# A change to a kernel

A Trainium2 kernel in Tile for eight cores. Each change is traced through the code before it is run; then its result is given, and at the end why.

## The inputs

From the reference program:

~~~python
D_MODEL = 1024
BATCH = 1
SEQ = 256
DEPTH = 2
HEAD_DIM = 64
CONV_CH = 256
CONV_WIDTH = 31
DSA_HEADS = 6
MOBA_HEADS = 6
DSA_W = DSA_HEADS * HEAD_DIM
MOBA_W = MOBA_HEADS * HEAD_DIM
MIX_W = CONV_CH + DSA_W + MOBA_W
IDX_HEADS = 4
IDX_DIM = 32
DSA_TOPK = 256
DSA_Q_BLOCK = 128
MOBA_BLOCK = 256
MOBA_TOPK = 3
MOBA_Q_BLOCK = 16
ROPE_THETA = 500000.0
ROPE_FRACTION = 4
N_EXPERTS = 16
N_EXPERT_GROUPS = 4
EXPERTS_PER_GROUP = N_EXPERTS // N_EXPERT_GROUPS
TOP_K = 2
D_EXPERT = 256
EPS = 1e-6
IN_SPLITS = (CONV_CH, CONV_CH, DSA_W, HEAD_DIM, HEAD_DIM, IDX_HEADS * IDX_DIM, IDX_DIM, IDX_HEADS, MOBA_W, MOBA_W, MOBA_W)
IN_W = 2 * CONV_CH + DSA_W + 2 * HEAD_DIM + IDX_HEADS * IDX_DIM + IDX_DIM + IDX_HEADS + 3 * MOBA_W
kernel_name = 'hybrid_conv_dsa_moba_moe_block'
F32 = jnp.float32
_drawn_inputs = setup_float32
def setup_float32(seed: int = 0) -> dict:
    key = jax.random.key(0)
    ks = jax.random.split(key, 18)
    def nrm(k, shape, s):
        return jax.random.normal(k, shape, F32) * s
    return {
        'x': nrm(ks[0], (BATCH, SEQ, D_MODEL), 1.0),
        'c': nrm(ks[1], (BATCH, D_MODEL), 1.0),
        'w_ada': nrm(ks[2], (DEPTH, D_MODEL, 6 * D_MODEL), 0.5 * D_MODEL ** -0.5),
        'b_ada': nrm(ks[3], (DEPTH, 6 * D_MODEL), 0.02),
        'g_mix': 1.0 + nrm(ks[4], (DEPTH, D_MODEL), 0.02),
        'w_in': nrm(ks[5], (DEPTH, D_MODEL, IN_W), D_MODEL ** -0.5),
        'w_dw': nrm(ks[6], (DEPTH, CONV_WIDTH, CONV_CH), CONV_WIDTH ** -0.5),
        'b_dw': nrm(ks[7], (DEPTH, CONV_CH), 0.02),
        'ln_conv_g': 1.0 + nrm(ks[8], (DEPTH, CONV_CH), 0.02),
        'ln_conv_b': nrm(ks[9], (DEPTH, CONV_CH), 0.02),
        'w_o': nrm(ks[10], (DEPTH, MIX_W, D_MODEL), MIX_W ** -0.5),
        'g_ffn': 1.0 + nrm(ks[11], (DEPTH, D_MODEL), 0.02),
        'w_router': nrm(ks[12], (D_MODEL, N_EXPERTS), D_MODEL ** -0.5),
        'b_router': nrm(ks[13], (N_EXPERTS,), 0.01),
        'w_gate': nrm(ks[14], (DEPTH, N_EXPERTS, D_MODEL, D_EXPERT), D_MODEL ** -0.5),
        'w_up': nrm(ks[15], (DEPTH, N_EXPERTS, D_MODEL, D_EXPERT), D_MODEL ** -0.5),
        'w_down': nrm(ks[16], (DEPTH, N_EXPERTS, D_EXPERT, D_MODEL), D_EXPERT ** -0.5),
        'g_final': 1.0 + nrm(ks[17], (D_MODEL,), 0.02),
    }
def setup_float32(seed=0):
    import zlib
    import numpy as np
    out = dict(_drawn_inputs(seed))
    spreads = {}
    factors = {'b_dw': 2.899, 'ln_conv_g': 2.867, 'ln_conv_b': 4.159, 'g_final': 2.876}
    for name, (base, spread) in spreads.items():
        noise = np.random.default_rng([zlib.crc32(name.encode()), seed]).standard_normal(out[name].shape)
        drawn = base * np.exp(spread * noise) if base else spread * noise
        out[name] = __import__('jax').numpy.asarray(drawn.astype(out[name].dtype))
    for name, factor in factors.items():
        out[name] = (out[name] * factor).astype(out[name].dtype)
    return out
def setup_inputs():
    return {k: jnp.asarray(v).astype(jnp.bfloat16) for k, v in setup_float32(0).items()}
~~~

## The kernel

This version passes the check below. Parts that the changes do not touch are left out, as marked.

~~~python
import math
import ml_dtypes
import numpy as np
import concourse.bass as bass
from concourse import mybir
BF = mybir.dt.bfloat16
F32 = mybir.dt.float32
ALU = mybir.AluOpType
ACT = mybir.ActivationFunctionType
AX = mybir.AxisListType
GROUP = [list(range(8))]
NEG = -1.0e30
# ... lines 13 to 16 left out
def _consts():
    bf = ml_dtypes.bfloat16
    ident = np.eye(128, dtype=np.float32)
    def rot(dim, reps):
# ... lines 21 to 32 left out
        c[:half] = np.cos(ang)
        c[half:r] = np.cos(ang)
        s[:half] = np.sin(ang)
        s[half:r] = np.sin(ang)
        return m, np.tile(c, (reps, 1)), np.tile(s, (reps, 1))
    r64, c64, s64 = rot(64, 2)
    r32, c32, s32 = rot(32, 4)
    q = np.arange(256)
    causal = np.where(q[None, :] <= q[:, None], 0.0, NEG)
    mats = np.concatenate([ident, r64, r32, causal[0:128, 0:128]], axis=1).astype(bf)
    id4 = np.tile(np.eye(32, dtype=np.float32), (4, 1))
    tabs = np.concatenate([c32, s32, c64, s64, id4], axis=1).astype(bf)
    core = np.zeros((8, 128, 640), np.float32)
    for r in range(8):
        t = slice(32 * r, 32 * r + 32)
        core[r, :, 0:32] = c32[:, t]
        core[r, :, 32:64] = s32[:, t]
        for i in range(2):
            k = slice(128 * i, 128 * i + 128)
            core[r, 32 * i:32 * i + 32, 64:192] = np.where(causal[t, k] < 0, NEG, -(2.0 ** -100) * q[None, k])
            for j in range(3):
                core[r, 32 * i:32 * i + 32, 192 + 96 * i + 32 * j:224 + 96 * i + 32 * j] = np.eye(32)
# ... lines 55 to 60 left out
def _body(tc, ins, outs):
    nc = tc.nc
    V, S, G, P, D = nc.vector, nc.scalar, nc.gpsimd, nc.tensor, nc.sync
    out = outs[0]
    mats_np, tabs_np, core_np = _consts()
# ... lines 66 to 71 stand in the diff
    tok0 = pid * 32
    with (
        tc.sbuf_pool(name="const", bufs=1) as cp,
        tc.sbuf_pool(name="wts", bufs=2) as wp,
        tc.sbuf_pool(name="wts1", bufs=1) as wq,
        tc.sbuf_pool(name="act", bufs=1) as ap,
        tc.psum_pool(name="ps", bufs=8) as pp,
    ):
        def ps(shape, dt=F32):
            return pp.tile(shape, dt, name="ps", tag="ps")
# ... lines 82 to 96 stand in the diff
        ada_src = [ins["w_ada"][l].rearrange("(p j) c -> p j c", p=128) for l in range(2)]
        ada0a = cp.tile([128, 8, 256], BF, name="ada0a")
        mats = cp.tile([128, 512], BF, name="mats")
        S.dma_start(out=mats[:], in_=mats_d[:])
        ident, r64, r32, diag = (mats[:, 128 * i:128 * i + 128] for i in range(4))
        for a in range(2):
            D.dma_start(out=xt[:, a], in_=ins["x"][0, 128 * a:128 * a + 128, :])
        D.dma_start(out=ada0a[:], in_=ada_src[0][:, :, bass.ds(pid * 256, 256)])
        xo = cp.tile([32, 1024], BF, name="xo")
        D.dma_start(out=xo[:], in_=ins["x"][0, bass.ds(tok0, 32), :])
        bada = cp.tile([96, 128], BF, name="bada")
        S.dma_start(out=bada[:], in_=ins["b_ada"][:].rearrange("l (r c) -> (l r) c", c=128))
        gv = cp.tile([40, 128], BF, name="gv")
        G.dma_start(out=gv[0:16], in_=ins["g_mix"][:].rearrange("l (r c) -> (l r) c", c=128))
        G.dma_start(out=gv[16:32], in_=ins["g_ffn"][:].rearrange("l (r c) -> (l r) c", c=128))
        G.dma_start(out=gv[32:40], in_=ins["g_final"][:].rearrange("(r c) -> r c", c=128))
        lnv = cp.tile([128, 2, 2, 2], BF, name="lnv")
        for i, n in enumerate(("ln_conv_g", "ln_conv_b")):
            G.dma_start(out=lnv[:, i], in_=ins[n][:].rearrange("l (p a) -> p l a", a=2))
        wr = cp.tile([128, 8, 16], BF, name="wr")
        G.dma_start(out=wr[:], in_=ins["w_router"][:].rearrange("(k p) e -> p k e", p=128))
        brt = cp.tile([32, 16], BF, name="brt")
        G.dma_start(out=brt[:], in_=ins["b_router"][:].rearrange("(o e) -> o e", o=1).to_broadcast([32, 16]))
        tabs = cp.tile([128, 1056], BF, name="tabs")
        core = cp.tile([128, 640], BF, name="core")
        negc = core[0:64, 64:192]
        rep3 = core[0:64, 192:384].rearrange("p (s m) -> p s m", s=2)
        gsel = core[0:16, 384:640].rearrange("p (i m) -> p i m", i=2)
        wdw = cp.tile([31, 2, 32], BF, name="wdw")
        bdw = cp.tile([32, 2], BF, name="bdw")
        W = [{}, {}]
        adab = [None, None]
        def load_sh(l):
            w = W[l]
# ... lines 131 to 147 stand in the diff
            G.tensor_copy(w["hd"][:, :, 4], w["sh"][:, :, 64:128])
        def load_cv(l):
            w = W[l]
            src = ins["w_in"][l].rearrange("(k p) c -> p k c", p=128)
# ... lines 152 to 162 stand in the diff
            D.dma_start(out=t[:], in_=ada_src[l][:, :, bass.ds(pid * n + (0 if l else 2048), n)])
            adab[l] = t
        def load_wo(l, part):
            w = W[l]
            wo = ins["w_o"][l]
            if part == 0:
                w["oc"] = wq.tile([128, 2, 1024], BF, name="woc")
# ... lines 170 to 177 left out
        def load_ex(l, *parts):
            w = W[l]
            for e, n in [((0, "gate"), (0, "up"), (1, "gate"), (1, "up"), (0, "down"), (1, "down"))[i] for i in parts]:
                k = 2 if n == "down" else 8
                t = wp.tile([128, k, 2048 // k], BF, name=f"w{n}{e}")
                D.dma_start(out=t[:], in_=ins["w_" + n][l, e].rearrange("(k p) c -> p k c", p=128))
                w[n, e] = t
        ones = cp.tile([128, 128], BF, name="ones")
        V.memset(ones[:], 1.0)
        cm = cp.tile([128, 128], BF, name="cm")
        G.memset(cm[:], -1.0 / 256)
        epst = cp.tile([128, 1], F32, name="epst")
        V.memset(epst[:], 1e-6)
        onef = cp.tile([128, 1], F32, name="onef")
# ... lines 192 to 198 left out
        c41 = cp.tile([128, 1], F32, name="c41")
        G.memset(c41[:], 41.0)
        bconv = cp.tile([128, 288], BF, name="bconv")
# ... lines 202 to 204 left out
        def silu_c():
            S.activation(out=ce[:], in_=cvec[:], func=ACT.Exp, scale=-1.0)
            V.tensor_scalar_add(ce[:], ce[:], 1.0)
            V.reciprocal(ce[:], ce[:])
            V.tensor_mul(cact[:], ce[:], cvec[:])
        def gemv(w, nt, name):
            p = ps([128, nt])
            for v in range(nt):
                for j in range(8):
                    P.matmul(p[:, v:v + 1], lhsT=w[:, j, 128 * v:128 * v + 128], rhs=cact[:, j:j + 1], start=(j == 0), stop=(j == 7))
            return p
        def gemv_out(p, nt, name):
            mine = cp.tile([128, nt], F32, name="mm" + name)
            S.copy(out=mine[:], in_=p[:])
            return mine
        def gather(mine, nt, name):
            ev = cp.tile([128, 8, nt], F32, name="me" + name)
            with tc.collective(replica_groups=GROUP, shared_outs=[ev[:]], sems=1) as cc:
                (r,) = cc.sems
                n, g = bcast(cc, ev[:], mine[:], r, repeat="R p f -> S p R f")
                cc.wait_inc(r, n, acquire=[ev[:]])
            return ev[:].rearrange("p r f -> p (r f)").rearrange("p (v k) -> p v k", k=8), g
        def tr(src, rows, cols, name, dt=F32):
            p = ps([cols, rows], BF)
            P.transpose(p[:], src, ident[0:rows, 0:rows])
            t = cp.tile([cols, rows], dt, name=name)
            V.tensor_copy(t[:], p[:])
            return t
        ssq = cp.tile([128, 2], F32, name="ssq")
# ... lines 234 to 243 stand in the diff
            V.tensor_scalar_mul(xt[:, a], xt[:, a], sas[a])
        def norm_x(a):
            px = [ps([128, 4, 128], BF) for _ in range(2)]
            for k in range(8):
                P.transpose(px[k // 4][:, k % 4], xt[:, a, k * 128:k * 128 + 128], ident)
            S.copy(out=xnT[:, 0:4, a * 128:a * 128 + 128], in_=px[0][:])
            V.tensor_copy(xnT[:, 4:8, a * 128:a * 128 + 128], px[1][:])
        wz = cp.tile([128, 256], BF, name="wz")
        G.memset(wz[:], 0.0)
        def warm(src, n):
# ... lines 254 to 280 stand in the diff
        bT = badaT[:].rearrange("p (l v k) -> p l v k", l=2, v=6)
        V.tensor_add(modl[0][:, 0:2], eva, bT[:, 0, 0:2])
        def scale_vec(l, sc, gi, name):
            a = cp.tile([128, 8], F32, name=name)
            V.scalar_tensor_tensor(out=a[:], in0=modl[l][:, sc], scalar=1.0, in1=gT[:, gi * 8:gi * 8 + 8], op0=ALU.add, op1=ALU.mult)
# ... lines 286 to 290 left out
        NP = (6, 2)
        HV = (slice(0, 6), slice(6, 8))
        def norm(x, A, sh, name, warmth=0, V=V, mid=None, halves=(0, 1)):
            sq = ap.tile([128, 8, 32], BF, name="nsq")
            xa = ap.tile([128, 8, 32], F32, name="nxa")
            p = ps([128, 32])
            for i in halves:
                S.activation(out=sq[:, HV[i]], in_=x[:, HV[i]], func=ACT.Square)
                V.tensor_tensor(out=xa[:, HV[i]], in0=x[:, HV[i]], in1=bc_half(A, i), op=ALU.mult)
                for k in range(8)[HV[i]]:
                    P.matmul(p[:], lhsT=ones[:], rhs=sq[:, k], start=(k == 0), stop=(k == 7))
            warm(wz[:], warmth)
            if mid:
                mid()
            rs = ap.tile([128, 32], F32, name="nrs")
            S.activation(out=rs[:], in_=p[:], func=ACT.Ln, scale=1.0 / 1024, bias=epst[:])
            S.activation(out=rs[:], in_=rs[:], func=ACT.Exp, scale=-0.5)
            h = [ap.tile([128, NP[i], 32], BF, name=f"{name}{i}") for i in range(2)]
            for i in range(2):
                nc.vector.tensor_tensor(out=xa[:, HV[i]], in0=xa[:, HV[i]], in1=rs[:].unsqueeze(1).to_broadcast([128, NP[i], 32]), op=ALU.mult)
                nc.vector.tensor_tensor(out=h[i][:], in0=xa[:, HV[i]], in1=bc_half(sh, i), op=ALU.add)
            return h
        A1s = [scale_vec(0, 1, 0, "A10"), None]
        A2s = [None, None]
        dg = []
        misc = {}
        def setup_late():
            lnT = cp.tile([128, 8], F32, name="lnT")
            lnf = lnv[:].rearrange("p n l a -> p (n l a)")
            S.copy(out=lnT[:, 0:8], in_=lnf)
            misc["lnT"] = lnT
            bdwf = cp.tile([32, 2], F32, name="bdwf")
            G.tensor_copy(bdwf[:], bdw[:])
            misc["bdwf"] = bdwf
        def make_dg(l):
            wdw4 = cp.tile([31, 4, 32], BF, name=f"wdw4{l}")
            p = ps([128, 31])
            G.tensor_copy(wdw4[:], wdw[:, l].unsqueeze(1).to_broadcast([31, 4, 32]))
            P.matmul(p[:], lhsT=wdw4[:].rearrange("p a b -> p (a b)"), rhs=ident[0:31, 0:31], start=True, stop=True)
            w4 = cp.tile([128, 32], F32, name=f"w4{l}")
            G.memset(w4[:], 0.0)
            S.copy(out=w4[:, 0:31], in_=p[:])
            d = cp.tile([128, 8, 32], BF, name=f"dg{l}")
            dg.append(d)
            return d, w4
        def fill_dg(d, w4, js):
            for j in js:
                r = slice(32 * j, 32 * j + 32)
                G.tensor_tensor(out=d[r], in0=tabs[r, 1024:1056].unsqueeze(1).to_broadcast([32, 8, 32]),
                                in1=w4[r].rearrange("p (i j) -> p i j", j=4)[:, :, j:j + 1].to_broadcast([32, 8, 32]), op=ALU.mult)
        for l in range(2):
            w = W[l]
            mod = modl[l]
            H = [ap.tile([128, 8, NP[i], 32], BF, name=f"H{i}") for i in range(2)]
            def make_H(ks, eng):
                for k in ks:
                    dst = H[k // 6][:, :, k % 6, :]
                    srcx = xnT[:, k].rearrange("p (r t) -> p r t", t=32)
                    if eng is S:
                        S.activation(out=dst, in_=srcx, func=ACT.Identity, scale=A1s[0][:, k:k + 1], bias=mod[:, 0, k:k + 1])
# ... lines 351 to 360 stand in the diff
            if l == 0:
                evb = cp.tile([128, 8, 4], F32, name="meb")
            blk = tc.collective(replica_groups=GROUP, shared_outs=[t[:] for t in ([dqr, ycr, ymr] + (H if l else [evb]))], sems=5)
            cc = blk.__enter__()
# ... lines 365 to 380 left out
            def own_rope(prq):
                a1 = ap.tile([128, 32], F32, name="iq1")
                V.tensor_tensor(out=a1[:], in0=piq[:], in1=core[:, 0:32], op=ALU.mult)
                a2 = ap.tile([128, 32], F32, name="iq2")
                V.tensor_tensor(out=a2[:], in0=prq[:], in1=core[:, 32:64], op=ALU.mult)
                V.tensor_tensor(out=iq[:], in0=a1[:], in1=a2[:], op=ALU.add)
            if l:
                for i in range(2):
# ... lines 389 to 409 stand in the diff
                    S.activation(out=ge[:], in_=pc[1][:], func=ACT.Relu, bias=c41[:])
                    S.activation(out=ge[:], in_=ge[:], func=ACT.Exp, scale=-1.0, bias=c41[:])
                elif step == 1:
                    S.activation(out=ge[:], in_=ge[:], func=ACT.Ln, bias=onef[:])
                else:
                    S.activation(out=ge[:], in_=ge[:], func=ACT.Exp, scale=-1.0)
            pq = [ps([128, 256]) for _ in range(2)]
            rawq = ap.tile([128, 2, 256], BF, name="qkraw")
            def qk_proj(i):
                for k in range(8):
                    P.matmul(pq[i][:], lhsT=w["hd"][:, k, 2 * i:2 * i + 2, :].rearrange("p a b -> p (a b)"), rhs=H[k // 6][:, :, k % 6, :], start=(k == 0), stop=(k == 7))
            def qk_evac(i):
                if i:
                    S.copy(out=rawq[:, 1], in_=pq[1][:])
                else:
                    S.mul(rawq[:, 0], pq[0][:], 0.125)
            if l:
                conv_proj(1, range(4))
            else:
                warm(wz[:], 2)
            ikc = ap.tile([128, 256], BF, name="ikc")
            iks = ap.tile([128, 256], BF, name="iks")
            V.tensor_tensor(out=iks[:], in0=pik[:], in1=tabs[:, 256:512], op=ALU.mult)
            V.tensor_tensor(out=ikc[:], in0=pik[:], in1=tabs[:, 0:256], op=ALU.mult)
            prk = ps([128, 256])
            if l:
# ... lines 436 to 450 stand in the diff
                r = slice(32 * h, 32 * h + 32)
                pl = ps([64, 128])
                for i in range(2):
                    P.matmul(pl[32 * i:32 * i + 32], lhsT=iq[r], rhs=ik[r, 128 * i:128 * i + 128], start=True, stop=True, tile_position=(32 * h, 32 * i))
                if h == 3:
                    V.tensor_scalar(out=sc2[:], in0=pl[:], scalar1=0.0, scalar2=wi[:, 3:4], op0=ALU.max, op1=ALU.mult)
# ... lines 457 to 496 left out
            qk = ap.tile([128, 2, 256], BF, name="qk")
            pv = ps([128, 256])
            def qk_rot(i):
                P.matmul(prq[i][:], lhsT=r64, rhs=q2[:, i], start=True, stop=False)
                P.matmul(prq[i][:], lhsT=ident, rhs=q1[:, i], start=False, stop=True)
            def v_proj(ks):
# ... lines 503 to 510 stand in the diff
                qk_evac(1)
                conv_proj(1, range(8))
            else:
# ... lines 514 to 516 left out
                conv_gate(1)
                qk_proj(1)
# ... lines 519 to 526 stand in the diff
            if l == 0:
# ... lines 528 to 531 left out
            for i in range(2):
                qk_rot(i)
                S.copy(out=qk[:, i], in_=prq[i][:])
            if l == 0:
                conv_gate(1)
                conv_gate(2)
            v_proj(range(4))
            lnT, bdwf = misc["lnT"], misc["bdwf"]
            av = ap.tile([128, 256], BF, name="av")
            def shift(js, eng):
                for j in js:
                    r = slice(32 * j, 32 * j + 32)
                    if eng is S:
                        S.copy(out=bconv[r, 30 - j:286 - j], in_=av[r])
                    else:
                        eng.tensor_copy(bconv[r, 30 - j:286 - j], av[r])
# ... lines 548 to 568 stand in the diff
            def recip(r, o):
                n = r.shape[0]
                return [lambda: V.reciprocal(r[:], r[:]),
                        lambda: V.tensor_copy(o[:, 0], r[:].unsqueeze(2).to_broadcast([n, 2, 64])),
                        lambda: V.tensor_tensor(out=o[:, 1], in0=r[:].unsqueeze(2).to_broadcast([n, 2, 64]), in1=o[:, 0], op=ALU.subtract)]
# ... lines 574 to 613 stand in the diff
            pTs = ap.tile([128, 3, 128], BF, name="pTs")
            S.copy(out=pTs[:], in_=pT[:])
            pd = [ps([96, 256]) for _ in range(2)]
            for i in range(2):
                P.matmul(pd[i][:], lhsT=dqr[:, 3 * i:3 * i + 3, :], rhs=qk[0:64, 1], start=True, stop=False)
            rc = recip(sums, rm)
# ... lines 620 to 641 left out
            def dsa_max(g):
# ... lines 643 to 667 stand in the diff
            pdTs = ap.tile([128, 2, 2, 96], BF, name="pdTs")
            pdT = [ps([128, 2, 96], BF) for _ in range(2)]
            pyd = ps([128, 96])
            prd = ap.tile([128, 96], F32, name="prd")
            def dsa_exp(g):
                S.activation(out=pdn[:, g], in_=pd[g][:], func=ACT.Exp, bias=mnd[g][:], accum_out=sud[:, g:g + 1])
# ... lines 674 to 676 left out
            def dsa_evac(g):
                if g:
                    V.tensor_copy(pdTs[:, g], pdT[g][:])
                else:
                    S.copy(out=pdTs[:, g], in_=pdT[g][:])
            def dsa_value(g):
                for i in range(2):
                    P.matmul(pyd[64 * g:64 * g + 64], lhsT=vv[:, i, 0, :], rhs=pdTs[:, g, i], start=(i == 0), stop=(i == 1))
# ... lines 685 to 708 stand in the diff
                for m in range(NP[i]):
                    c = slice(128 * (6 * i + m), 128 * (6 * i + m) + 128)
                    for h in range(4):
# ... lines 712 to 725 stand in the diff
            dsa_recip(0)
            dsa_recip(1)
            S.copy(out=prd[:], in_=prr[:, 256:352])
            out_moba(0)
            out_moba(1)
            V.tensor_scalar_add(ze[:], ze[:], 1.0)
# ... lines 732 to 745 left out
            for i in range(2):
                for m in range(8)[HV[i]]:
                    for r in range(2):
# ... lines 749 to 755 stand in the diff
            aT = ap.tile([128, 4, 256], BF, name="aT")
            gbc = ap.tile([128, 2, 256], BF, name="gbc")
            pgu = [[ps([128, 2, 256]) for _ in range(2)] for _ in range(2)]
            sg = [[ap.tile([128, 256], BF, name=f"sg{e}{m}") for m in range(2)] for e in range(2)]
            def ffn_in(e, m, i):
                for k in range(8):
                    P.matmul(pgu[e][m][:, i], lhsT=w["gate" if i == 0 else "up", e][:, k, 128 * m:128 * m + 128], rhs=H2[k // 6][:, :, k % 6, :], start=(k == 0), stop=(k == 7))
# ... lines 763 to 771 left out
            blk = tc.collective(replica_groups=GROUP, shared_outs=[t[:] for t in (H2 + orc + [gts] + ([] if l else [evc]))], sems=6)
            cc = blk.__enter__()
            if True:
                for i in range(2):
                    nh, gh = bcast(cc, H2[i][:], h2[i][:], cc.sems[i], repeat="R p k t -> S p R k t")
                pr = ps([32, 16])
# ... lines 778 to 786 stand in the diff
                S.activation(out=aff[:], in_=pr[:], func=ACT.Exp, scale=-1.0)
# ... lines 788 to 826 left out
                n, g = bcast(cc, gts[:], gown[:], cc.sems[2], repeat="R e t -> S e R t")
# ... lines 828 to 830 left out
                cc.wait_inc(cc.sems[2], n, acquire=[gts[:]])
            if l == 0:
# ... lines 833 to 839 stand in the diff
            V.tensor_copy(gbc[:, 0], pgb[:, 0])
            S.copy(out=gbc[:, 1], in_=pgb[:, 1])
# ... lines 842 to 845 left out
            psx = [ps([128, 32 * NP[i]]) for i in range(2)]
            xT = ap.tile([128, 8, 32], F32, name=f"xT{l + 1}")
# ... lines 848 to 863 left out
            for m in range(8):
                dst = ob[m // 6][:, :, m % 6, :]
# ... lines 866 to 870 left out
                if m in (5, 7):
                    i = m // 6
                    n, g = bcast(cc, orc[i][:], ob[i][:], cc.sems[3 + i], rearrange="R p S m t -> S p R m t")
            S.preload_act_table_set("natural_log_exp_and_others")
            if l == 0:
                mmc = gemv_out(gemv(adab[1], 6, "c"), 6, "c")
                nc_, g = bcast(cc, evc[:], mmc[:], cc.sems[5], repeat="R p f -> S p R f")
# ... lines 878 to 884 stand in the diff
                cc.wait_inc(cc.sems[3 + i], n, acquire=[orc[i][:]])
            if l == 0:
                cc.wait_inc(cc.sems[5], nc_, acquire=[evc[:]])
            blk.__exit__(None, None, None)
# ... lines 889 to 894 stand in the diff
                V.tensor_tensor(out=xT[:, HV[i]], in0=psx[i][:].rearrange("p (m t) -> p m t", t=32), in1=x2[:, HV[i]], op=ALU.add)
            if l == 0:
                V.tensor_add(modl[1][:], evc[:].rearrange("p r f -> p (r f)").rearrange("p (v k) -> p v k", k=8), bT[:, 1])
                A1s[1] = scale_vec(1, 1, 1, "A11")
# ... lines 899 to 909 left out
        S.activation(out=rs[:], in_=prs[:], func=ACT.Ln, scale=1.0 / 1024, bias=epst[0:32])
        S.activation(out=rs[:], in_=rs[:], func=ACT.Exp, scale=-0.5)
# ... lines 912 to 917 left out
        S.activation(out=of[1][:], in_=pf[1][:].rearrange("p k d -> p (k d)"), func=ACT.Copy, scale=rs[:])
        with tc.collective(replica_groups=GROUP, shared_outs=[oall[:, 0], oall[:, 1]], sems=2) as cc:
            for i in range(2):
                n = cc.remote_dma_broadcast_einops(oall[:, i], of[i][:], remote_sem=cc.sems[i], repeat="R t d -> S t R d")
            for i in range(2):
                cc.wait_inc(cc.sems[i], n, acquire=[oall[:, i]])
        for i, eng in ((0, D), (1, S)):
            eng.dma_start(out=o3[:, :, 512 * i:512 * i + 512], in_=oall[:, i])
~~~

## The check

Each version is built for the chip and then run in the instruction-level simulator with its race detector on. The run must end, and the outputs must be finite and agree with the reference within bounds. A version can fail by a data race, a semaphore race, a deadlock, NaN or inf, wrong values, a read of memory that it has not written, or a refusal by the build. The simulator fills memory that was never written with NaN and refuses most reads of bytes that still belong to an earlier tile. Tile gives a tile its slot at its first write; tiles of one tag take their slots in the order in which the code first writes them, while other ready work may be reordered; a deadlock over slots is found when the kernel is built.

## Change 1, to the kernel above

~~~diff
--- before.py
+++ after.py
@@ -66,6 +66,7 @@
     mats_d = nc.inline_tensor(mats_np, name="c_mats")
     tabs_d = nc.inline_tensor(tabs_np, name="c_tabs")
     core_d = nc.inline_tensor(core_np, name="c_core")
+    gate_f = nc.dram_tensor("gate_f", [16, 2], F32)
     gate_d = nc.dram_tensor("gate_d", [16, 2], BF)
     pid = nc.sync.partition_id()
     hd = nc.sync.snap(pid % 6)
@@ -82,15 +83,13 @@
         pre = S.preload_act_table_set("natural_log_exp_and_others")
         ngate = [0]
         def bcast(cc, dst, src, sem, **kw):
+            return cc.remote_dma_broadcast_einops(dst, src, remote_sem=sem, **kw), src
+        def after(src):
             i = ngate[0]
             ngate[0] += 1
-            gt = cp.tile([1, 2], BF, name=f"gate{i}")
-            n = cc.remote_dma_broadcast_einops(dst, src, remote_sem=sem, **kw)
-            G.memset(gt[:], 0.0)
-            return n, (i, gt)
-        def after(g):
-            i, gt = g
-            D.dma_start(out=gate_d[i:i + 1, :], in_=gt[:])
+            while len(src.shape) > 2:
+                src = src[:, 0]
+            D.dma_start(out=(gate_f if src.dtype == F32 else gate_d)[i:i + 1, :], in_=src[0:1, 0:2])
         cvec = cp.tile([128, 8], BF, name="cvec")
         S.dma_start(out=cvec[:], in_=ins["c"][0].rearrange("(p j) -> p j", p=128))
         xt = cp.tile([128, 2, 1024], BF, name="xt")
@@ -131,17 +130,14 @@
             src = ins["w_in"][l].rearrange("(k p) c -> p k c", p=128)
             w["sh"] = wp.tile([128, 8, 292], BF, name="wsh")
             D.dma_start(out=w["sh"][:], in_=src[:, :, 896:1188])
-        def make_ik(l, eng):
-            w = W[l]
-            w["ik"] = wq.tile([128, 8, 4, 32], BF, name="wik")
-            eng.tensor_copy(w["ik"][:], w["sh"][:, :, 256:288].unsqueeze(2).to_broadcast([128, 8, 4, 32]))
-        def load_hd(l):
+        def load_hd(l, slots=range(4)):
             w = W[l]
             src = ins["w_in"][l].rearrange("(k p) c -> p k c", p=128)
-            w["hd"] = wq.tile([128, 8, 6, 64], BF, name="whd")
-            D.dma_start(out=w["hd"][:, :, 0], in_=src[:, :, bass.ds(hd * 64 + 512, 64)])
-            for i in range(3):
-                D.dma_start(out=w["hd"][:, :, 2 * i + 1], in_=src[:, :, bass.ds(hd * 64 + 1188 + 384 * i, 64)])
+            if 0 in slots:
+                w["hd"] = wq.tile([128, 8, 6, 64], BF, name="whd")
+            for i in slots:
+                o, c = (2 * i - 1, 804 + 384 * i) if i else (0, 512)
+                D.dma_start(out=w["hd"][:, :, o], in_=src[:, :, bass.ds(hd * 64 + c, 64)])
         def copy_hd(l):
             w = W[l]
             G.tensor_copy(w["hd"][:, :, 2], w["sh"][:, :, 0:64])
@@ -152,11 +148,6 @@
             w["cv"] = wq.tile([128, 8, 2, 32], BF, name="wcv")
             for i in (1, 0):
                 D.dma_start(out=w["cv"][:, :, i], in_=src[:, :, bass.ds(tok0 + 256 * i, 32)])
-            w["cv4"] = wq.tile([128, 8, 2, 4, 32], BF, name="wcv4")
-        def copy_cv(l, e1, e0):
-            w = W[l]
-            for i, e in ((1, e1), (0, e0)):
-                e.tensor_copy(w["cv4"][:, :, i], in_=w["cv"][:, :, i].unsqueeze(2).to_broadcast([128, 8, 4, 32]))
         def load_ada(l):
             n = 768 if l else 512
             t = wq.tile([128, 8, n], BF, name=f"adab{l}", tag="big")
@@ -234,10 +225,9 @@
         junk = cp.tile([128, 2, 1024], BF, name="junk")
         xnT = cp.tile([128, 8, 256], BF, name="xnT")
         sas = [ssq[:, a:a + 1] for a in range(2)]
+        silu_c()
         S.activation(out=junk[:, 0], in_=xt[:, 0], func=ACT.Square, accum_out=sas[0])
         V.tensor_tensor_reduce(out=junk[:, 1], in0=xt[:, 1], in1=xt[:, 1], scale=1.0, scalar=0.0, op0=ALU.mult, op1=ALU.add, accum_out=sas[1])
-        silu_c()
-        badaT = tr(bada[:], 96, 128, "badaT")
         for a in range(2):
             S.activation(out=sas[a], in_=sas[a], func=ACT.Ln, scale=1.0 / 1024, bias=epst[:])
             S.activation(out=sas[a], in_=sas[a], func=ACT.Exp, scale=-0.5)
@@ -254,27 +244,27 @@
             p = ps([128, 256])
             for i in range(n):
                 P.matmul(p[:], lhsT=ident[0:src.shape[0]], rhs=src, start=True, stop=True)
-        norm_x(0)
         load_sh(0)
+        eva, g_a = gather(gemv_out(gemv(ada0a, 2, "a"), 2, "a"), 2, "a")
+        after(g_a)
         D.dma_start(out=core[:], in_=core_d[bass.ds(pid, 1)].rearrange("o p m -> (o p) m"))
         D.dma_start(out=tabs[:], in_=tabs_d[:])
+        load_hd(0)
         D.dma_start(out=wdw[:], in_=ins["w_dw"][:, :, bass.ds(tok0, 32)].rearrange("l w c -> w l c"))
         D.dma_start(out=bdw[:], in_=ins["b_dw"][:, bass.ds(tok0, 32)].rearrange("l c -> c l"))
-        eva, g_a = gather(gemv_out(gemv(ada0a, 2, "a"), 2, "a"), 2, "a")
-        after(g_a)
-        load_hd(0)
         load_cv(0)
         load_ada(0)
         load_wo(0, 0)
         load_wo(0, 1)
+        badaT = tr(bada[:], 96, 128, "badaT")
+        norm_x(0)
         norm_x(1)
-        make_ik(0, G)
         copy_hd(0)
         xT = ap.tile([128, 8, 32], F32, name="xT0")
         pxo = ps([128, 8, 32], BF)
         for k in range(8):
             P.transpose(pxo[:, k], xo[:, k * 128:k * 128 + 128], ident[0:32, 0:32])
-        V.tensor_copy(xT[:], pxo[:])
+        S.copy(out=xT[:], in_=pxo[:])
         gT = tr(gv[:], 40, 128, "gT")
         warm(wz[:], 7)
         modl = [cp.tile([128, 6, 8], F32, name=f"mod{l}") for l in range(2)]
@@ -351,10 +341,11 @@
                     else:
                         eng.tensor_scalar(out=dst, in0=srcx, scalar1=A1s[0][:, k:k + 1], scalar2=mod[:, 0, k:k + 1], op0=ALU.mult, op1=ALU.add)
             if l == 0:
-                make_H((0, 2, 3, 4, 5, 6), V)
-                h1 = norm(xT, A1s[l][:], mod[:, 0], "h1", 5, G, lambda: make_H((1, 7), S))
-            else:
-                h1 = norm(xT, A1s[l][:], mod[:, 0], "h1", 7)
+                make_H((0, 2, 3, 4, 6), V)
+                h1 = norm(xT, A1s[l][:], mod[:, 0], "h1", 3, G, lambda: make_H((1, 5, 7), S))
+            else:
+                warm(wz[:], 2)
+                h1 = norm(xT, A1s[l][:], mod[:, 0], "h1", 9)
             dqr = ap.tile([64, 8, 32], BF, name="dqr")
             ycr = ap.tile([128, 2, 32], BF, name="ycr")
             ymr = ap.tile([128, 4, 32], BF, name="ymr")
@@ -389,21 +380,22 @@
                     n, g = bcast(cc, H[i][:], h1[i][:], cc.sems[i], repeat="R p k t -> S p R k t")
                 own_rope(own_idx())
                 warm(wz[:], 6)
-                copy_cv(1, G, G)
                 fill_dg(*dgw, range(4))
                 for i in range(2):
                     cc.wait_inc(cc.sems[i], n, acquire=[H[i][:]])
                 after(g)
+                load_hd(1, (2, 3))
                 load_wo(1, 0)
                 load_wo(1, 1)
                 load_wo(1, 2)
+                load_ex(1, 0)
             pik = ps([128, 256])
             for k in range(8):
-                P.matmul(pik[:], lhsT=w["ik"][:, k].rearrange("p a b -> p (a b)"), rhs=H[k // 6][:, :, k % 6, :], start=(k == 0), stop=(k == 7))
+                P.matmul(pik[:], lhsT=w["sh"][:, k, 256:288].unsqueeze(1).to_broadcast([128, 4, 32]), rhs=H[k // 6][:, :, k % 6, :], start=(k == 0), stop=(k == 7))
             pc = [ps([128, 256]) for _ in range(2)]
             def conv_proj(i, ks):
                 for k in ks:
-                    P.matmul(pc[i][:], lhsT=w["cv4"][:, k, i].rearrange("p a b -> p (a b)"), rhs=H[k // 6][:, :, k % 6, :], start=(k == 0), stop=(k == 7))
+                    P.matmul(pc[i][:], lhsT=w["cv"][:, k, i].unsqueeze(1).to_broadcast([128, 4, 32]), rhs=H[k // 6][:, :, k % 6, :], start=(k == 0), stop=(k == 7))
             ge = ap.tile([128, 256], F32, name="ge")
             def conv_gate(step):
                 if step == 0:
@@ -436,15 +428,13 @@
                 conv_proj(1, range(4, 8))
             else:
                 priq = own_idx()
-                setup_late()
-                dgw = make_dg(0)
-                fill_dg(*dgw, (0, 1))
             P.matmul(prk[:], lhsT=r32, rhs=iks[:], start=True, stop=False)
             P.matmul(prk[:], lhsT=ident, rhs=ikc[:], start=False, stop=True)
             ik = ap.tile([128, 256], BF, name="ik")
             S.copy(out=ik[:], in_=prk[:])
             if l == 0:
                 own_rope(priq)
+                setup_late()
             sc = ap.tile([64, 128], F32, name="sc")
             sc2 = ap.tile([64, 128], F32, name="sc2")
             for h in (3, 0, 2, 1):
@@ -503,8 +493,6 @@
                 for k in ks:
                     P.matmul(pv[:], lhsT=w["hd"][:, k, 4:6, :].rearrange("p a b -> p (a b)"), rhs=H[k // 6][:, :, k % 6, :], start=(k == 0), stop=(k == 7))
             if l == 0:
-                G.tensor_copy(w["cv4"][:, :, 1], in_=w["cv"][:, :, 1].unsqueeze(2).to_broadcast([128, 8, 4, 32]))
-                V.tensor_copy(w["cv4"][:, :, 0], in_=w["cv"][:, :, 0].unsqueeze(2).to_broadcast([128, 8, 4, 32]))
                 qk_proj(0)
                 qk_evac(0)
                 qk_proj(1)
@@ -519,8 +507,12 @@
                 qk_evac(1)
                 conv_gate(2)
                 conv_proj(0, range(4))
+            if l == 0:
+                dgw = make_dg(0)
             for i in range(2):
                 G.tensor_tensor(out=q1[:, i], in0=rawq[:, i], in1=tabs[:, 512:768], op=ALU.mult)
+            if l == 0:
+                fill_dg(*dgw, range(4))
             def q2_mul(i):
                 return lambda: V.tensor_tensor(out=q2[:, i], in0=rawq[:, i], in1=tabs[:, 768:1024], op=ALU.mult)
             topk(["M", "R", q2_mul(0), "M", q2_mul(1), "R"] if l == 0 else ["M", "R", "M", q2_mul(0), "R", q2_mul(1), "M"])
@@ -548,21 +540,26 @@
             def glu_conv():
                 V.tensor_tensor(out=av[:], in0=pc[0][:], in1=ge[:], op=ALU.mult)
             topk("MRMRMRMR" if l == 0 else [glu_conv] + list("RMRMR"))
-            pS = ps([128, 384])
-            P.matmul(pS[:, 0:128], lhsT=qk[64:128, 0, 0:128], rhs=qk[64:128, 1, 0:128], start=True, stop=False)
-            P.matmul(pS[:, 0:128], lhsT=ident, rhs=diag, start=False, stop=True)
-            P.matmul(pS[:, 128:256], lhsT=qk[64:128, 0, 128:256], rhs=qk[64:128, 1, 0:128], start=True, stop=True)
-            P.matmul(pS[:, 256:384], lhsT=qk[64:128, 0, 128:256], rhs=qk[64:128, 1, 128:256], start=True, stop=False)
-            P.matmul(pS[:, 256:384], lhsT=ident, rhs=diag, start=False, stop=True)
+            pS = [ps([128, 128]), ps([128, 256])]
+            P.matmul(pS[0][:], lhsT=qk[64:128, 0, 0:128], rhs=qk[64:128, 1, 0:128], start=True, stop=False)
+            P.matmul(pS[0][:], lhsT=ident, rhs=diag, start=False, stop=True)
+            P.matmul(pS[1][:, 0:128], lhsT=qk[64:128, 0, 128:256], rhs=qk[64:128, 1, 0:128], start=True, stop=True)
+            P.matmul(pS[1][:, 128:256], lhsT=qk[64:128, 0, 128:256], rhs=qk[64:128, 1, 128:256], start=True, stop=False)
+            P.matmul(pS[1][:, 128:256], lhsT=ident, rhs=diag, start=False, stop=True)
+            py = ps([32, 256])
+            def conv_taps():
+                for i in range(8):
+                    P.matmul(py[:], lhsT=dg[l][:, i], rhs=bconv[:, 4 * i:4 * i + 256], start=(i == 0), stop=(i == 7))
+            if l:
+                shift((1, 3), S)
+                shift((0, 2), G)
+                conv_taps()
             v_proj(range(4, 8))
             n, g = bcast(cc, dqr[:], qk[0:64, 0, :], cc.sems[2], rearrange="R c (S t) -> S c R t", sizes={"S": 8})
             cc.wait_inc(cc.sems[2], n, acquire=[dqr[:]])
             after(g)
             if l == 0:
                 load_wo(0, 2)
-                fill_dg(*dgw, (2, 3))
-            else:
-                load_ex(1, 0, 1)
             mx = [ap.tile([128, 1], F32, name=f"mx{i}") for i in range(2)]
             sums = ap.tile([128, 2], F32, name="sums")
             rm = ap.tile([128, 2, 2, 64], BF, name="rm")
@@ -574,40 +571,45 @@
             pm = ap.tile([128, 384], BF, name="pm")
             halves = (slice(0, 128), slice(128, 384))
             def pm_max(i):
-                return lambda: V.tensor_reduce(out=mx[i][:], in_=pS[:, halves[i]], op=ALU.max, axis=AX.X, negate=True)
+                return lambda: V.tensor_reduce(out=mx[i][:], in_=pS[i][:], op=ALU.max, axis=AX.X, negate=True)
             def pm_exp(i):
-                S.activation(out=pm[:, halves[i]], in_=pS[:, halves[i]], func=ACT.Exp, bias=mx[i][:], accum_out=sums[:, i:i + 1])
+                S.activation(out=pm[:, halves[i]], in_=pS[i][:], func=ACT.Exp, bias=mx[i][:], accum_out=sums[:, i:i + 1])
             topk(["M", glu_conv, "R", pm_max(0), "M", pm_max(1), "R"] if l == 0 else [pm_max(0), "M", pm_max(1), "R"])
-            shift((0, 2), G)
-            shift((1, 3), S)
             vT = ap.tile([128, 256], BF, name="vT")
-            S.copy(out=vT[:], in_=pv[:])
-            pm_exp(0)
-            pm_exp(1)
             pvt = ps([128, 2, 128], BF)
             vv = ap.tile([128, 2, 2, 64], BF, name="vv")
-            def v_tr():
-                for j in range(2):
-                    P.transpose(pvt[:, j], vT[:, 128 * j:128 * j + 128], ident)
-            if l:
-                v_tr()
+            yc = ap.tile([32, 256], BF, name="yc")
+            if l:
+                pm_exp(0)
+                S.activation(out=yc[:], in_=py[:], func=ACT.Identity, bias=bdwf[:, l:l + 1])
+                pm_exp(1)
+                S.copy(out=vT[:], in_=pv[:])
+            else:
+                shift((1, 3), S)
+                shift((0, 2), G)
+                S.copy(out=vT[:], in_=pv[:])
+                pm_exp(0)
+                pm_exp(1)
+                pmb = gemv(adab[0], 4, "b")
+                conv_taps()
+                S.activation(out=yc[:], in_=py[:], func=ACT.Identity, bias=bdwf[:, l:l + 1])
+            for j in range(2):
+                P.transpose(pvt[:, j], vT[:, 128 * j:128 * j + 128], ident)
+            if l:
                 S.copy(out=vv[:], in_=pvt[:].rearrange("p j (i d) -> p j i d", i=2))
-                warm(wz[:], 2)
-            else:
-                pmb = gemv(adab[0], 4, "b")
-            py = ps([32, 256])
-            for i in range(8):
-                P.matmul(py[:], lhsT=dg[l][:, i], rhs=bconv[:, 4 * i:4 * i + 256], start=(i == 0), stop=(i == 7))
-            if l == 0:
-                v_tr()
-            yc = ap.tile([32, 256], BF, name="yc")
-            S.activation(out=yc[:], in_=py[:], func=ACT.Identity, bias=bdwf[:, l:l + 1])
             acq = []
             def send(dst, src, sem):
                 n, g = bcast(cc, dst[:], src, sem, rearrange="R (c a) (S t) -> S (R c) a t", sizes={"S": 8, "c": 16})
                 acq.append((sem, n, dst))
                 return g
-            send(ycr, yc[:], cc.sems[3])
+            def wait_in(*sems):
+                for a in [a for a in acq if a[0] in sems]:
+                    acq.remove(a)
+                    cc.wait_inc(a[0], a[1], acquire=[a[2][:]])
+            g = send(ycr, yc[:], cc.sems[3])
+            if l:
+                after(g)
+                load_ex(1, 1)
             pT = ps([128, 3, 128], BF)
             for i in range(3):
                 P.transpose(pT[:, i], pm[:, 128 * i:128 * i + 128], ident)
@@ -643,25 +645,55 @@
                 V.tensor_reduce(out=mnd[g][:], in_=pd[g][:], op=ALU.max, axis=AX.X, negate=True)
             if l:
                 moba_value()
+                wait_in(cc.sems[3])
+            z = ap.tile([128, 2, 32], F32, name="z")
+            lr = ap.tile([128, 32], F32, name="lr")
+            zq = ap.tile([128, 2, 32], BF, name="zq")
+            pz = ps([128, 2, 32])
+            def pz_mm():
+                for a in range(2):
+                    P.matmul(pz[:, a], lhsT=cm[:], rhs=ycr[:, 0], start=True, stop=False)
+                    P.matmul(pz[:, a], lhsT=cm[:], rhs=ycr[:, 1], start=False, stop=False)
+                    P.matmul(pz[:, a], lhsT=ident, rhs=ycr[:, a], start=False, stop=True)
+            def ln_vec(i):
+                return lnT[:, 4 * i + 2 * l:4 * i + 2 * l + 2].unsqueeze(2).to_broadcast([128, 2, 32])
+            if l:
+                pz_mm()
+                S.activation(out=zq[:], in_=pz[:], func=ACT.Square)
+            def z_scale():
+                V.tensor_tensor(out=z[:], in0=pz[:], in1=ln_vec(0), op=ALU.mult)
+            def z_norm():
+                V.tensor_tensor(out=z[:], in0=z[:], in1=lr[:].unsqueeze(1).to_broadcast([128, 2, 32]), op=ALU.mult)
+            def z_shift():
+                V.tensor_tensor(out=z[:], in0=z[:], in1=ln_vec(1), op=ALU.add)
+            def z_var():
+                pvr = ps([128, 32])
+                for r in range(2):
+                    P.matmul(pvr[:], lhsT=ones[:], rhs=zq[:, r], start=(r == 0), stop=(r == 1))
+                S.activation(out=lr[:], in_=pvr[:], func=ACT.Ln, scale=1.0 / 256, bias=epst[:])
+                S.activation(out=lr[:], in_=lr[:], func=ACT.Exp, scale=-0.5)
             for i in range(2):
                 mask(i)
-            if l == 0:
+            if l:
+                z_var()
+                z_scale()
+            else:
                 moba_value()
-                dsa_max(0)
+            dsa_max(0)
             V.tensor_tensor(out=ym[:], in0=pym[:], in1=prb[:], op=ALU.mult)
-            if l:
-                dsa_max(0)
             dsa_max(1)
             g = send(ymr, ym[:], cc.sems[4])
-            if l == 0:
+            if l:
+                z_norm()
+                z_shift()
+            else:
                 mmb = gemv_out(pmb, 4, "b")
                 n, _ = bcast(cc, evb[:], mmb[:], cc.sems[0], repeat="R p f -> S p R f")
                 acq.append((cc.sems[0], n, evb))
-            for sem, n, dst in acq:
-                cc.wait_inc(sem, n, acquire=[dst[:]])
+            wait_in(*[a[0] for a in acq])
             blk.__exit__(None, None, None)
             after(g)
-            load_ex(l, *((0, 1, 2, 3) if l == 0 else (2, 3, 4, 5)))
+            load_ex(l, *((0, 1, 2, 3) if l == 0 else (2, 3, 4)))
             pdn = ap.tile([96, 2, 256], BF, name="pdn")
             sud = ap.tile([96, 2], F32, name="sud")
             rd = ap.tile([96, 2, 2, 64], BF, name="rd")
@@ -685,24 +717,14 @@
             def dsa_recip(g):
                 for j in range(2):
                     P.matmul(prr[64 * g:64 * g + 64, 256:352], lhsT=rd[:, j, g], rhs=ident[0:96, 0:96], start=(j == 0), stop=(j == 1))
-            z = ap.tile([128, 2, 32], F32, name="z")
-            lr = ap.tile([128, 32], F32, name="lr")
-            zq = ap.tile([128, 2, 32], BF, name="zq")
-            pz = ps([128, 2, 32])
-            for a in range(2):
-                P.matmul(pz[:, a], lhsT=cm[:], rhs=ycr[:, 0], start=True, stop=False)
-                P.matmul(pz[:, a], lhsT=cm[:], rhs=ycr[:, 1], start=False, stop=False)
-                P.matmul(pz[:, a], lhsT=ident, rhs=ycr[:, a], start=False, stop=True)
-            def ln_vec(i):
-                return lnT[:, 4 * i + 2 * l:4 * i + 2 * l + 2].unsqueeze(2).to_broadcast([128, 2, 32])
             dsa_exp(0)
-            S.activation(out=zq[:], in_=pz[:], func=ACT.Square)
+            if l == 0:
+                pz_mm()
+                S.activation(out=zq[:], in_=pz[:], func=ACT.Square)
+                z_scale()
             dsa_exp(1)
-            pvr = ps([128, 32])
-            for r in range(2):
-                P.matmul(pvr[:], lhsT=ones[:], rhs=zq[:, r], start=(r == 0), stop=(r == 1))
-            S.activation(out=lr[:], in_=pvr[:], func=ACT.Ln, scale=1.0 / 256, bias=epst[:])
-            S.activation(out=lr[:], in_=lr[:], func=ACT.Exp, scale=-0.5)
+            if l == 0:
+                z_var()
             warm(wz[:], 2)
             pod = [ps([128, NP[i], 32]) for i in range(2)]
             def out_moba(i):
@@ -712,14 +734,18 @@
                         P.matmul(pod[i][:, m], lhsT=w["om"][:, h, c], rhs=ymr[0:96, h], start=(m == 0 and h == 0), stop=False)
             dsa_norm(0)
             dsa_norm(1)
-            V.tensor_tensor(out=z[:], in0=pz[:], in1=ln_vec(0), op=ALU.mult)
-            for f in recip(sud, rd):
-                f()
-            V.tensor_tensor(out=z[:], in0=z[:], in1=lr[:].unsqueeze(1).to_broadcast([128, 2, 32]), op=ALU.mult)
-            V.tensor_tensor(out=z[:], in0=z[:], in1=ln_vec(1), op=ALU.add)
-            ze = ap.tile([128, 2, 32], F32, name="ze")
+            rr = recip(sud, rd)
+            rr[0]()
+            rr[1]()
             dsa_evac(0)
             dsa_evac(1)
+            if l:
+                rr[2]()
+            else:
+                z_norm()
+                rr[2]()
+                z_shift()
+            ze = ap.tile([128, 2, 32], F32, name="ze")
             S.activation(out=ze[:], in_=z[:], func=ACT.Exp, scale=-1.0)
             dsa_value(0)
             dsa_value(1)
@@ -749,7 +775,7 @@
                         P.matmul(pod[i][:, m % 6], lhsT=w["oc"][:, r, 128 * m:128 * m + 128], rhs=ycn[:, r], start=False, stop=(r == 1 and m in (5, 7)))
                 V.tensor_tensor(out=xd[:, HV[i]], in0=pod[i][:], in1=bc_half(g1, i), op=ALU.mult)
                 V.tensor_tensor(out=x2[:, HV[i]], in0=xd[:, HV[i]], in1=xT[:, HV[i]], op=ALU.add)
-            warm(wz[:], 3)
+            warm(wz[:], 5)
             h2 = norm(x2, A2s[l][:], mod[:, 3], "h2", 9)
             H2 = [ap.tile([128, 8, NP[i], 32], BF, name=f"H2{i}") for i in range(2)]
             gts = ap.tile([16, 8, 32], BF, name="gts")
@@ -778,9 +804,8 @@
                 for k in range(8):
                     P.matmul(pr[:], lhsT=h2[k // 6][:, k % 6], rhs=wr[:, k], start=(k == 0), stop=(k == 7))
                 warm(wz[:], 8)
-                if l == 0:
-                    after(gh)
-                    load_ex(0, 4, 5)
+                after(gh)
+                load_ex(l, *((4, 5) if l == 0 else (5,)))
                 for i in range(2):
                     cc.wait_inc(cc.sems[i], nh, acquire=[H2[i][:]])
                 aff = ap.tile([32, 16], F32, name="aff")
@@ -833,7 +858,7 @@
                 after(g)
                 load_ada(1)
                 load_sh(1)
-                load_hd(1)
+                load_hd(1, (0,))
             pgb = ps([128, 2, 256])
             for i in range(2):
                 P.matmul(pgb[:, i], lhsT=gsel[:, i, :], rhs=gts[:].rearrange("e r t -> e (r t)"), start=True, stop=True)
@@ -878,7 +903,6 @@
                 warm(wz[:], 3)
                 dgw = make_dg(1)
                 copy_hd(1)
-                make_ik(1, G)
             else:
                 warm(wz[:], 12)
             for i in range(2):
@@ -889,6 +913,7 @@
             if l == 0:
                 after(g)
                 load_cv(1)
+                load_hd(1, (1,))
             for i in range(2):
                 for r in range(8):
                     P.matmul(psx[i][:], lhsT=ident, rhs=orc[i][:, r].rearrange("p m t -> p (m t)"), start=(r == 0), stop=(r == 7))
~~~

### Trace

1. Hunks in order.
- `gate_f` is a new DRAM [16,2] F32 tensor. `bcast` now returns `src`, and `after` sends `src[0:1, 0:2]` to a gate row on D.
- `make_ik` and `wik` go. `load_hd` takes `slots`. `copy_cv` and `wcv4` go.
- `silu_c`, `badaT`, `norm_x(0)`, the gather and the loads are reordered. The copy to `xT` moves to S.
- The `make_H` split changes, and so do the warm counts.
- In layer 1, `load_hd(1, (2, 3))` and `load_ex(1, 0)` follow the H send.
- The `pik` and `conv_proj` stationaries become step-0 broadcasts of `sh` and `cv`.
- `setup_late`, `make_dg` and `fill_dg` move.
- `pS` becomes two PSUM tiles. `py` and `conv_taps` come earlier in layer 1.
- `send` gets `wait_in`, and `pz`, `z` and `lr` work moves into the block for layer 1.
- `load_ex` parts are redistributed, `recip` is split, and `load_hd(1, ...)` is spread over three places.

2. `after`: is every operand a legal plain copy? Sources are `mine` [128,2] F32, `h1[i]` and `h2[i]` [128,NP,32] (one `src[:, 0]` gives [128,32]), `qk[0:64, 0, :]` [64,256], `yc` [32,256], `ym`, `gown` and `mmc` [128,6] F32. All leave [1,2] after slicing. The Trainium skill's DMA page ties casts to GpSimd, so a sync DMA must keep its dtype. F32 sources go to `gate_f`, and the visible others (`h1`, `h2`, `qk`, `yc`) are BF into `gate_d`. `ym` and `gown` are declared in left-out lines, but both feed BF-typed destinations. Calls: `g_a`, H, dqr twice, yc once, ym twice, `gh` twice, gts once, `mmc` once: 11 rows of 16, each row written once. Nothing reads the gate tensors.

3. Does the gate still order anything needed for correctness? It only delays loads on D; Tile places the waits for the tiles that those loads write. The new read of `src` is a read beside the broadcast's read, and a later rewrite of that tile waits for it. A timing device, therefore.

4. `load_hd` slots. i=0: o=0, c=512. i=1: o=1, c=1188. i=2: o=3, c=1572. i=3: o=5, c=1956. The old code gave 1188+384*i at 2i+1, which is the same. Highest column: 5*64+1956+64 = 2340 = IN_W. For layer 1, `(0,)` runs first and creates `W[1]["hd"]`; then `copy_hd(1)` fills 2 and 4, `(1,)` follows after the block, and `(2, 3)` in layer 1. All six are in code order before `qk_proj` and `v_proj` of layer 1. `whd` has one slot; its layer 0 readers precede `load_hd(1, (0,))` in layer 0, so D waits only for finished or earlier work.

5. Broadcast stationaries: `w["sh"][:, k, 256:288].unsqueeze(1).to_broadcast([128, 4, 32])` is [128,4,32] with steps 0 and 1, 128 columns, K=128, matching `pik` [128,256]. Is a 3-D stationary taken? The untouched `lhsT=dqr[:, 3 * i:3 * i + 3, :]` is one. The partition dimension is dim 0; a zero step on a later free dimension is an ordinary element step. The values equal those of the old copies. `sh` and `cv` are DMA-written under those names before use: `load_sh(0)`, `load_cv(0)`, `load_sh(1)` at the gts gate and `load_cv(1)` after the block. No visible line still names `ik` or `cv4` in `W`.

6. Prologue moves. `silu_c` uses `cvec`, loaded first. `gemv` needs `cact`, written by `silu_c`. `badaT` is still written before `bT`. `norm_x(0)` reads `xt` after the scaling. `copy_hd(0)` follows `load_sh(0)` and `load_hd(0)`. `make_H` takes 0,2,3,4,6 on V and 1,5,7 on S: eight indices, each once. S may read PSUM and cast for `xT`.

7. Depthwise weights: `make_dg(0)` and `fill_dg(range(4))` now come before `topk`, and `conv_taps` reads `dg[0]` later. Rows 0..127 are filled by j=0..3. `setup_late` precedes `misc["lnT"]`. In layer 1 `dg[1]` is appended at the end of layer 0 and filled after the H send. This order closes.

8. Layer 1 `conv_taps` before `v_proj(range(4, 8))`: does it see `bconv` written? `glu_conv` stands in the preceding `topk`, `shift((1, 3), S)` and `shift((0, 2), G)` cover all four 32-row groups, then the taps read. In layer 0 `glu_conv` runs in the later `topk`, with shifts and taps after it. The `pv` accumulation is interrupted by matmuls into other tiles. By the PSUM page of the Trainium skill a `first_mm` clears only its own bank, so the sum in `pv` survives.

9. `pS` split: [128,128] and [128,256], `pm` halves 128 and 256. In `pS[1]` the second `start=True` clears bits after the first group has finished; data stay and nothing adds to columns 0:128 again. Correct.

10. PSUM slots, eight. At `pS` in layer 0: `pc[0]`, `pv`, `pS[0]`, `pS[1]` live; `pc[0]` goes with `glu_conv`. Then `pmb`, `py`, `pvt` join as `pv` and the `pS` pair leave. Layer 1 at the early taps: `pv`, two `pS`, `py`. At `z_var`: `pd[0]`, `pd[1]`, `prr`, `pym`, `pz`, `pvr`: six (lines 620 to 667 are partly left out). Each is released by an instruction that itself reads no later PSUM tile. `pz` leaves at `z_scale`, before `pod` and the later tiles. No cycle is visible.

11. `wait_in`: could a wait be lost? Layer 1: `acq` holds the ycr entry when `wait_in(cc.sems[3])` runs, so it is waited on and removed; then `pz_mm` reads `ycr` after its acquire. `ymr` enters later and the last `wait_in` takes it. Layer 0: entries for sems 3, 4 and 0 are all taken at the end. The list is copied before removal, and each removal meets its own tuple at the front. Every semaphore is waited once with its n. Reading an acquired output within the block matches how `dqr` is read for `pd`.

12. z chain. Layer 1: `pz_mm`, `zq`, `z_var` (lr), `z_scale`, `z_norm`, `z_shift`, then `ze`. Layer 0: `z_scale` after `zq`, `z_var`, then `z_norm`, `rr[2]`, `z_shift`, `ze`. `rr[2]` reads `o[:, 0]` from `rr[1]`, and `dsa_recip` comes afterwards. Same arithmetic.

13. `load_ex`: layer 0 parts 0-3 and 4,5; layer 1 parts 0; 1; 2,3,4; 5. All six are written before the expert matmuls. Two slots per tag serve two layers. SBUF shrinks by the 2048+4096 bytes per partition of `wik` and `wcv4`, and by the small `gate` tiles.

14. Forecast: no fault found. The riskiest new access is the layer 1 `pz_mm` reading `ycr` inside the open collective, closed by `wait_in(cc.sems[3])` with its acquire. What remains is the left-out PSUM tiles and how the builder takes a zero-step stationary. A pass is expected.

Verdict before the run: it passes the check (chance of passing: 80 in 100).

### Result

The version was refused by the build.

~~~text
AssertionError: matmul: the stationary operand (lhsT) lowers to [[2336, 128], [0, 4], [1, 32]], which must be a [K, M] pattern with exactly one free dimension (got 3 dims including the partition dim); slice or rearrange lhsT so its free dims merge (the compiler back end: "RHS AP can only have one free dimension")
~~~

## Trying a fix

The build refuses a stationary operand of [[2336, 128], [0, 4], [1, 32]]. The row of 2336 elements is 8 * 292, so this is `w["sh"]` in the `pik` matmul: `unsqueeze(1).to_broadcast([128, 4, 32])` leaves a step-0 dim of 4 beside a step-1 dim of 32, which cannot merge. Step 5 took `lhsT=dqr[:, 3 * i:3 * i + 3, :]` for a precedent, but its 3 rows of 32 are contiguous and merge into one dim of 96. The change set the fault off when it dropped `wik`. `conv_proj` has the same slip on `w["cv"]`. Each stationary needs 128 contiguous columns with the four repeats written out, so `wik` and `wcv4` must return. Splitting into 32-column matmuls would be untried here; the copies passed before.

~~~diff
--- before.py
+++ after.py
@@ -131,4 +131,8 @@
             w["sh"] = wp.tile([128, 8, 292], BF, name="wsh")
             D.dma_start(out=w["sh"][:], in_=src[:, :, 896:1188])
+        def make_ik(l, eng):
+            w = W[l]
+            w["ik"] = wq.tile([128, 8, 4, 32], BF, name="wik")
+            eng.tensor_copy(w["ik"][:], w["sh"][:, :, 256:288].unsqueeze(2).to_broadcast([128, 8, 4, 32]))
         def load_hd(l, slots=range(4)):
             w = W[l]
@@ -149,4 +153,9 @@
             for i in (1, 0):
                 D.dma_start(out=w["cv"][:, :, i], in_=src[:, :, bass.ds(tok0 + 256 * i, 32)])
+            w["cv4"] = wq.tile([128, 8, 2, 4, 32], BF, name="wcv4")
+        def copy_cv(l, e1, e0):
+            w = W[l]
+            for i, e in ((1, e1), (0, e0)):
+                e.tensor_copy(w["cv4"][:, :, i], in_=w["cv"][:, :, i].unsqueeze(2).to_broadcast([128, 8, 4, 32]))
         def load_ada(l):
             n = 768 if l else 512
@@ -260,4 +269,5 @@
         norm_x(0)
         norm_x(1)
+        make_ik(0, G)
         copy_hd(0)
         xT = ap.tile([128, 8, 32], F32, name="xT0")
@@ -381,4 +391,5 @@
                 own_rope(own_idx())
                 warm(wz[:], 6)
+                copy_cv(1, G, G)
                 fill_dg(*dgw, range(4))
                 for i in range(2):
@@ -392,9 +403,9 @@
             pik = ps([128, 256])
             for k in range(8):
-                P.matmul(pik[:], lhsT=w["sh"][:, k, 256:288].unsqueeze(1).to_broadcast([128, 4, 32]), rhs=H[k // 6][:, :, k % 6, :], start=(k == 0), stop=(k == 7))
+                P.matmul(pik[:], lhsT=w["ik"][:, k].rearrange("p a b -> p (a b)"), rhs=H[k // 6][:, :, k % 6, :], start=(k == 0), stop=(k == 7))
             pc = [ps([128, 256]) for _ in range(2)]
             def conv_proj(i, ks):
                 for k in ks:
-                    P.matmul(pc[i][:], lhsT=w["cv"][:, k, i].unsqueeze(1).to_broadcast([128, 4, 32]), rhs=H[k // 6][:, :, k % 6, :], start=(k == 0), stop=(k == 7))
+                    P.matmul(pc[i][:], lhsT=w["cv4"][:, k, i].rearrange("p a b -> p (a b)"), rhs=H[k // 6][:, :, k % 6, :], start=(k == 0), stop=(k == 7))
             ge = ap.tile([128, 256], F32, name="ge")
             def conv_gate(step):
@@ -494,4 +505,5 @@
                     P.matmul(pv[:], lhsT=w["hd"][:, k, 4:6, :].rearrange("p a b -> p (a b)"), rhs=H[k // 6][:, :, k % 6, :], start=(k == 0), stop=(k == 7))
             if l == 0:
+                copy_cv(0, G, V)
                 qk_proj(0)
                 qk_evac(0)
@@ -904,4 +916,5 @@
                 dgw = make_dg(1)
                 copy_hd(1)
+                make_ik(1, G)
             else:
                 warm(wz[:], 12)
~~~

Both stationaries become contiguous runs of 128 columns, and every copy stands after its load and before its first matmul. The two tiles bring back 2048 + 4096 bytes per partition, which fitted before, and the change adds no other large SBUF tile. No PSUM tile is added. What the build had not reached remains open: the order of PSUM slots around `py`, `pz` and `pvr`, and the gate copies of later sources. These look sound, so a pass is likely. Chance of passing: 84 in 100.

The patched version passed the check.

The run confirms that both stationaries now build and that the moves the build had not reached pass; the patched version was not run on a chip. The patch cures the fault, giving up the dropped copies and their 6144 bytes per partition. "must return" is too strong: four 32-column matmuls per `k`, each writing its own 32 output partitions, are another way, which was not run. "needs 128 contiguous columns" is too strong as well: the message asks for one free dimension, not for a step of one. Nor is that form quite "untried here": the matmuls into `pl[32 * i:32 * i + 32]` have 32-column stationaries, with `tile_position`, though they contract over 32 rows and not over 128.

## Why change 1 failed

The rule comes from the builder's message: the stationary operand of a plain matmul (without `perf_mode=DoubleRow`) must have exactly one free dimension after mergeable ones are merged. By the arithmetic of steps, two dimensions with counts above one merge only if the outer step equals the inner step times the inner count; here that would be 32, and the outer step is 0. Before the change the copies wrote the four repeats into memory, so `.rearrange("p a b -> p (a b)")` gave a single run. The refusal of the `conv_proj` operand was never run by itself; it follows from the same rule.

On a chip. The build refuses this version, so no program exists and nothing reaches a chip.

The trace in hindsight. Step 5 asked "Is a 3-D stationary taken?" and compared the written rank with that of a slice, not the lowered strides. Its next sentence, that a zero step "is an ordinary element step", is true as far as it goes, but it does not answer the builder's test, which counts free dims.

The removed code gave the hint: it materialised the copies and then merged their dims with `.rearrange("p a b -> p (a b)")`, as the `hd` stationaries still do in the patched version. Step 14 named the zero-step stationary as a remaining doubt, yet ranked the `ycr` read as riskiest and forecast a pass.

To carry over. When a change replaces a materialised copy by a `to_broadcast` view as a matmul's `lhsT`, write out its [step, count] pairs and check that the free dims merge into one. A contiguous multi-dim slice that is accepted is no precedent for a view with a zero step.
